# A change to a kernel

A Trainium2 kernel in Tile. Each change is traced through the code before it is run; then its result is given, and at the end why.

## The inputs

From the reference program:

~~~python
D_MODEL = 2048
BATCH = 1
SEQ = 512
DEPTH = 1
CHUNK = 64
HEAD_DIM = 128
N_HEADS_SB = 8
N_HEADS_FOX = 8
W_SB = N_HEADS_SB * HEAD_DIM
W_FOX = N_HEADS_FOX * HEAD_DIM
MIX_WIDTH = W_SB + W_FOX
IN_COLS = 3 * W_SB + 3 * W_FOX + N_HEADS_FOX
D_FF = 4 * D_MODEL
Q_BLOCK = 128
EPS = 1e-6
kernel_name = "hybrid_stickbreaking_fox_block"
_drawn_inputs = setup_inputs
def setup_inputs(seed: int = 0) -> dict:
    key = jax.random.key(seed)
    ks = jax.random.split(key, 12)
    f32 = jnp.float32
    x = jax.random.normal(ks[0], (BATCH, SEQ, D_MODEL), f32)
    g_attn = 1.0 + 0.05 * jax.random.normal(ks[1], (DEPTH, D_MODEL), f32)
    w_in = jax.random.normal(ks[2], (DEPTH, D_MODEL, IN_COLS), f32) * D_MODEL ** -0.5
    b_f = jax.random.uniform(ks[3], (DEPTH, N_HEADS_FOX), f32, 1.0, 4.0)
    g_out_sb = 1.0 + 0.05 * jax.random.normal(ks[4], (DEPTH, W_SB), f32)
    g_out_fox = 1.0 + 0.05 * jax.random.normal(ks[5], (DEPTH, W_FOX), f32)
    w_out = jax.random.normal(ks[6], (DEPTH, MIX_WIDTH, D_MODEL), f32) * MIX_WIDTH ** -0.5
    g_mlp = 1.0 + 0.05 * jax.random.normal(ks[7], (DEPTH, D_MODEL), f32)
    w_up = jax.random.normal(ks[8], (DEPTH, D_MODEL, D_FF), f32) * D_MODEL ** -0.5
    w_down = jax.random.normal(ks[9], (DEPTH, D_FF, D_MODEL), f32) * D_FF ** -0.5
    g_final = 1.0 + 0.05 * jax.random.normal(ks[10], (D_MODEL,), f32)
    return {"x": x, "g_attn": g_attn, "w_in": w_in, "b_f": b_f,
            "g_out_sb": g_out_sb, "g_out_fox": g_out_fox, "w_out": w_out,
            "g_mlp": g_mlp, "w_up": w_up, "w_down": w_down, "g_final": g_final}
def setup_inputs(seed=0):
    import zlib
    import numpy as np
    out = dict(_drawn_inputs(seed))
    spreads = {}
    factors = {}
    for name, (base, spread) in spreads.items():
        noise = np.random.default_rng([zlib.crc32(name.encode()), seed]).standard_normal(out[name].shape)
        drawn = base * np.exp(spread * noise) if base else spread * noise
        out[name] = __import__('jax').numpy.asarray(drawn.astype(out[name].dtype))
    for name, factor in factors.items():
        out[name] = (out[name] * factor).astype(out[name].dtype)
    return out
~~~

## The kernel

This version passes the check below. Parts that the changes do not touch are left out, as marked.

~~~python
from contextlib import ExitStack
import concourse.bass as bass
import concourse.tile as tile
from concourse import mybir
from concourse._compat import with_exitstack
from concourse.masks import make_identity
F32 = mybir.dt.float32
F32R = mybir.dt.float32r
AF = mybir.ActivationFunctionType
ALU = mybir.AluOpType
PSUM = bass.MemoryType.PSUM
P = 128
NT = 512
TB = NT // P
D = 2048
KC = D // P
NH = 8
DFF = 4 * D
EPS = 1e-6
SCALE = P ** -0.5
NEG = -1.0e30
WSB = NH * P
O1 = 6 * WSB
NU = DFF // P // 2
OFF_Q = [896, 1024, 512, 0]
OFF_T = [0, 512, 1024, 896]
@with_exitstack
def block_kernel(ctx, tc, x, g_attn, w_in, b_f, g_out_sb, g_out_fox, w_out, g_mlp, w_up, w_down, g_final, y):
    nc = tc.nc
    pe, act, dve, pool, sp = nc.tensor, nc.scalar, nc.vector, nc.gpsimd, nc.sync
    x = x[0]
    y = y[0]
    w_in, w_out, w_up, w_down = w_in[0], w_out[0], w_up[0], w_down[0]
    cp = ctx.enter_context(tc.tile_pool(name="const", bufs=1))
    wp = ctx.enter_context(tc.tile_pool(name="w", bufs=3))
    cp.tile([P, 96], F32, name="pad0")
    pad = ctx.enter_context(tc.tile_pool(name="pad", bufs=1, side="right"))
    pad.tile([P, 120], F32, name="pad2")
    up_cm = tc.tile_pool(name="u", bufs=1, side="right")
    up = up_cm.__enter__()
    dp = ctx.enter_context(tc.tile_pool(name="dp", bufs=1, space=bass.MemoryType.DRAM))
    acc_cm = tc.tile_pool(name="acc", bufs=4, space=PSUM)
    acc = acc_cm.__enter__()
    lows = [None]
    def split(hi, lo, src, scale=None):
        if scale is None:
            ins = act.copy(hi, src)
            lows[0] = dve.tensor_tensor(lo, src, hi.bitcast(F32), op=ALU.subtract)
        else:
            ins = act.mul(hi, src, scale)
            dve.scalar_tensor_tensor(lo, src, scale, hi.bitcast(F32), op0=ALU.mult, op1=ALU.subtract)
        return ins
    more_parts, turn = [], [0]
    def hi_lo(n):
        turn[0] += 1
        i = turn[0] % (3 + len(more_parts))
        if i >= 3:
            return [w[:, :n] for w in more_parts[i - 3]()]
        return [wp.tile([P, 2 * NT], F32R, tag=f"w{c}", name=f"w{c}")[:, :n] for c in "hl"]
    def load_w(src, a, b):
        raw = wp.tile([P, a, b], F32, tag="wraw", name="wraw")
        src = src if isinstance(src, list) else [src]
        for i, r in enumerate(src):
            n = b // len(src)
            sp.dma_start(raw[:, :, i * n:(i + 1) * n], r)
        out = []
        per = min(a, 2 * NT // b)
        for i in range(0, a, per):
            hi, lo = (w.rearrange("p (a b) -> p a b", a=per) for w in hi_lo(per * b))
            split(hi, lo, raw[:, i:i + per, :])
            out += [(hi[:, j, :], lo[:, j, :]) for j in range(per)]
        return out
    def mm3(out, sh, sl, mh, ml, first, last):
        pe.matmul(out, sh, mh, start=first, stop=False, skip_group_check=True)
        pe.matmul(out, sh, ml, start=False, stop=False, skip_group_check=True)
        pe.matmul(out, sl, mh, start=False, stop=last, skip_group_check=True)
    def rsqrt(out, v, a, b):
        act.activation(a, v, AF.Ln)
        act.activation(a, a, AF.Exp, scale=-0.5)
        dve.scalar_tensor_tensor(b, a, -0.5, v, op0=ALU.mult, op1=ALU.mult)
        dve.tensor_tensor(b, b, a, op=ALU.mult)
        dve.scalar_tensor_tensor(out, b, 1.5, a, op0=ALU.add, op1=ALU.mult)
    def row_rstd(ss, name):
        v = cp.tile([P, TB], F32, name=name + "v")
        dve.tensor_reduce(v, ss, axis=mybir.AxisListType.X, op=ALU.add)
        dve.tensor_scalar(v, v, 1.0 / D, EPS, op0=ALU.mult, op1=ALU.add)
        a = cp.tile([P, TB], F32, name=name + "a")
        b = cp.tile([P, TB], F32, name=name + "b")
        rsqrt(v, v, a, b)
        return v
    def along_free(trp, r, wide):
        for t in range(TB):
            dve.tensor_copy(wide[:, t * P:(t + 1) * P], r[:, t:t + 1].to_broadcast([P, P]))
        ps = trp.tile([P, NT], F32, tag="tr", name="trb")
        for t in range(TB):
            pe.transpose(ps[:, t * P:(t + 1) * P], wide[:, t * P:(t + 1) * P], ident)
        return ps
    def u_tile(c):
        return tuple(up.tile([P, NT], F32R, tag=f"u{p}{c}", name=f"u{p}") for p in "hl")
    ident = cp.tile([P, P], F32, name="ident")
    make_identity(nc, ident)
    g_rows = cp.tile([KC, P], F32, name="g_rows")
    act.dma_start(g_rows, g_attn[0].rearrange("(h p) -> h p", p=P))
    act.preload_act_table_set("natural_log_exp_and_others")
    g_in = cp.tile([P, KC], F32, name="g_in")
    g_rest = cp.tile([P, KC + 2 * NH], F32, name="g_rest")
    g_up, g_sb, g_fx = g_rest[:, :KC], g_rest[:, KC:KC + NH], g_rest[:, KC + NH:]
    bf = cp.tile([P, NH], F32, name="bf")
    cp.tile([P, 16], F32, name="pad1")
    sums = cp.tile([P, TB, 4], F32, name="ss1")
    ss1, last_sum, before_last = sums[:, :, :2], sums[:, 0, 2:3], sums[:, 1, 2:3]
    ss2 = cp.tile([P, TB, 4], F32, name="ss2")
    ss3 = cp.tile([P, TB, 4], F32, name="ss3")
    mixp_cm = tc.tile_pool(name="mix", bufs=1, side="right")
    mixp = mixp_cm.__enter__()
    mixed = mixp.tile([P, 2 * NH, NT], F32, name="mixed")
    with (
        tc.tile_pool(name="hp", bufs=1) as hp,
        tc.tile_pool(name="att", bufs=1, side="right") as at,
    ):
        utri = at.tile([P, P], F32R, name="utri")
        onesr = at.tile([P, P], F32R, name="onesr")
        hH = hp.tile([P, KC, NT], F32R, name="hH")
        hL = hp.tile([P, KC, NT], F32R, name="hL")
        xq = x.rearrange("(t p) c -> p t c", p=P)
        def transpose_x(k, trp):
            c, i = divmod(k, 4)
            ps = trp.tile([P, NT], F32, tag="tr", name="tr")
            for t in range(TB):
                pe.transpose(ps[:, t * P:(t + 1) * P], mixed[:, 4 * c + t, i * P:(i + 1) * P], ident)
            return split(hH[:, k, :], hL[:, k, :], ps, g_in[:, k:k + 1])
        def accumulate_v(c0, m, steps, prepare=None, more=None):
            per = NT // m
            banks = [acc.tile([P, NT], F32, tag="acc", name="accv") for _ in range(2 if more is not None else TB // per)]
            if more is not None:
                banks += [more.tile([P, NT], F32, tag="more", name="accm") for _ in range(2)]
            ps = [banks[t // per][:, t % per * m:(t % per + 1) * m] for t in range(TB)]
            k1 = 0
            for step in steps:
                k0, k1 = k1, k1 + step
                if prepare is not None:
                    prepare(k0, step)
                w = load_w([w_in[k0 * P:(k0 + step) * P, c:c + m // len(c0)].rearrange("(a p) c -> p a c", p=P) for c in c0],
                           step, m)
                for t in range(TB):
                    ts = slice(t * P, (t + 1) * P)
                    for i in range(step):
                        k = k0 + i
                        mm3(ps[t], hH[:, k, ts], hL[:, k, ts], *w[i], k == 0 and t % per == 0, k == KC - 1)
            return ps
        def take_v(ps, pairs=1):
            vs = [tuple(at.tile([P, TB, 2 * P], F32R, tag=f"v{c}", name=f"v{c}", bufs=3) for c in "hl") for _ in range(pairs)]
            for t in range(TB):
                for i, (vh, vl) in enumerate(vs):
                    split(vh[:, t, :], vl[:, t, :], ps[t][:, i * 2 * P:(i + 1) * 2 * P], r1[:, t:t + 1])
            return vs
        def project_q(c0, c, rb):
            ps = acc.tile([P, NT], F32, tag="acc", name="accq")
            step = 8
            for k0 in range(0, KC, step):
                w = load_w(w_in[k0 * P:(k0 + step) * P, c0:c0 + P].rearrange("(a p) c -> p a c", p=P), step, P)
                for i in range(step):
                    k = k0 + i
                    mm3(ps, *w[i], hH[:, k, :], hL[:, k, :], k == 0, k == KC - 1)
            f = at.tile([P, NT], F32, tag="uh4", name="qf")
# ... lines 166 to 169 left out
        def wide(name, dt=F32):
            return at.tile([P, 1280], dt, tag=name, name=name)
        def scores(q, k):
            s = atp.tile([P, 1536], F32, tag="s", name="s")
            for i in (3, 2, 0, 1):
                n = (i + 1) * P
                qs = slice(i * P, (i + 1) * P)
                mm3(s[:, OFF_Q[i]:OFF_Q[i] + n], q[0][:, qs], q[1][:, qs], k[0][:, :n], k[1][:, :n], i != 0, True)
            return s[:, :1280]
        def rows(w):
            return [w[:, OFF_Q[i]:OFF_Q[i] + (i + 1) * P] for i in range(TB)]
        def causal(w, op, fill):
            for d, n in ((w[:, P:1280].rearrange("p (a b) -> p a b", b=384)[:, :, 256:], 3), (w[:, 896:1024], 1)):
                pool.affine_select(out=d, in_=d, compare_op=op, fill=fill, base=0,
                                   pattern=[[0, n], [-1, P]] if n > 1 else [[-1, P]], channel_multiplier=1)
        def weigh(h, v, hc, w, gv, left=2):
            pt = atp.tile([P, 1536], F32, tag="s", name="pt")
# ... lines 187 to 193 left out
            if left == 0:
                oq = atp.tile([P, 1536], F32, tag="s", name="oq")
                o, q = oq[:, :NT], oq[:, NT:2 * NT]
            else:
                o, q = atp.tile([P, NT], F32, tag="o", name="o"), None
# ... lines 199 to 202 left out
            if left == 0:
                os_, ra = (at.tile([P, NT], F32, name=f"{c}_last") for c in ("os", "ra"))
            else:
                os_ = at.tile([P, NT], F32, tag="ul4", name="os")
                ra = at.tile([P, NT], F32, tag="uh5", name="ra")
            if left == 1:
                n1 = at.tile([P, 2 * NT], F32, tag="vh", name="n1", bufs=3)
                n2 = at.tile([P, 2 * NT], F32R, tag="vl", name="n2", bufs=3)
# ... lines 211 to 217 left out
            if q is None:
                q = atp.tile([P, NT], F32, tag="o", name="ssq")
# ... lines 220 to 238 left out
        def attend_fox(h, v, hc, q, k):
            ck = atp.tile([P, NT], F32, tag="o", name="ck")
            pe.matmul(ck, nsel[:, h, :], ckT, start=True, stop=True)
            cb = at.tile([P, NT], F32, tag="ul5", name="cb")
# ... lines 243 to 248 left out
            ml = at.tile([P, P], F32, tag="ml", name="ml")
# ... lines 250 to 260 left out
        order = [NH + h for h in (6, 7, 0, 1, 2, 3, 4, 5)] + list(range(NH))
        def v_columns(h):
            return 2 * WSB + h * P if h < NH else o0 + 2 * WSB + (h - NH) * P
        with tc.tile_pool(name="tr0", bufs=2, space=PSUM) as trp:
            def columns(out, v, n):
                ps = trp.tile([P, NT], F32, tag="tr", name="trg")
                pe.transpose(ps[:, :n], v, ident[:n, :n])
                dve.tensor_copy(out, ps[:, :n])
            def column_vectors(out, *rows):
                n = sum(r.shape[0] for r in rows)
                v = at.tile([n, P], F32, tag="rows", name="rows")
                i = 0
                for r in rows:
                    act.dma_start(v[i:i + r.shape[0], :], r)
                    i += r.shape[0]
                columns(out, v, n)
            X_AT = {0: 1, 1: 1, 2: 2, 4: 2, 6: 2, 8: 4, 12: 4}
# ... lines 278 to 298 left out
            psr = along_free(trp, r1, at.tile([P, NT], F32, tag="uh4", name="rw"))
            rb = at.tile([P, NT], F32, name="rb")
            rbq = at.tile([P, NT], F32, name="rbq")
            act.copy(rb, psr)
            act.mul(rbq, psr, SCALE)
            s = at.tile([P, P], F32, tag="uh5", name="tri")
# ... lines 305 to 307 left out
            one = at.tile([P, P], F32, tag="ul5", name="one")
            pool.memset(one, 1.0)
            dve.tensor_copy(onesr, one)
            nsel = at.tile([P, NH, P], F32R, name="nsel")
# ... lines 312 to 317 left out
        with tc.tile_pool(name="attp", bufs=1, space=PSUM) as atp:
            fl = at.tile([P, TB, NH], F32, name="fl")
            chl = at.tile([P, TB, P], F32, name="chl")
            pool.memset(chl, 0.0)
            cr = at.tile([P, TB, NH], F32R, name="cr")
            cq = at.tile([P, TB, NH], F32, name="cq")
            lf = at.tile([P, TB, 2 * NH], F32R, name="lf")
            fe = at.tile([P, TB, NH], F32, name="fe")
# ... lines 326 to 333 left out
            cps = atp.tile([P, TB, 2 * NH], F32, tag="o", name="cps")
# ... lines 335 to 343 left out
            cT = atp.tile([P, NT], F32, tag="o", name="cT")
            for t in range(TB):
                pe.transpose(cT[:, t * P:(t + 1) * P], chl[:, t, :], ident)
            ckT = at.tile([P, NT], F32R, name="ckT")
            act.copy(ckT, cT)
            for n in range(0, 2 * NH, 2):
                def project(i):
                    h = order[n + i]
                    e = (o0 if h >= NH else 0) + h % NH * P
                    return project_q(e, 2 * i, rbq), project_q(e + WSB, 2 * i + 1, rb)
                def attend(i, qk):
                    h = order[n + i]
                    with tc.high_priority():
                        (attend_fox if h >= NH else attend_sb)(h % NH, v, i, *qk)
                qk = [project(0), project(1)]
                if n == 2 * NH - 2:
# ... lines 360 to 366 left out
    form = ctx.enter_context(tc.tile_pool(name="form", bufs=1, reuse_waits="tile"))
    F = {p: tuple(form.tile([P, KC // 2, 2 * P], F32R, tag=f"f{c}{p}", name=f"f{c}{p}") for c in "hl") for p in range(1, 8)}
    sm = ctx.enter_context(tc.tile_pool(name="sm", bufs=2, reuse_waits="tile"))
    xp_cm = tc.tile_pool(name="xp", bufs=1, reuse_waits="tile")
    xp = xp_cm.__enter__()
    trp_cm = tc.tile_pool(name="tr1", bufs=4, space=PSUM, reuse_waits="tile")
    trp = trp_cm.__enter__()
    xd = [dp.tile([P, TB, NT], F32, name=f"xd{n}") for n in range(4)]
    def a_form(p, c, out, s=None):
        a11, a21, a12, a22 = (c[:, :, i, j:j + 2 * P] for i in range(2) for j in (0, 2 * P))
        s = a22 if s is None else s
        if p == 5:
            dve.tensor_tensor(s, a21, a22, op=ALU.add)
        if p == 6:
            dve.tensor_tensor(s, s, a11, op=ALU.subtract)
        if p == 7:
            dve.tensor_tensor(a21, a11, a21, op=ALU.subtract)
        if p == 3:
            dve.tensor_tensor(a12, a12, s, op=ALU.subtract)
        split(*out, {1: a11, 2: a12, 5: s, 6: s, 4: a22, 7: a21, 3: a12}[p])
    A_ORDER = (1, 4, 5, 6, 2, 7, 3)
    for n in range(4):
        ns = slice(n * NT, (n + 1) * NT)
        ps = [acc.tile([P, NT], F32, tag="acc", name="acco") for _ in range(TB)]
        x2 = xp.tile([P, TB, NT], F32, tag="x2", name="x2")
        for k0 in range(0, 2 * NH, 2):
            e0 = order[k0]
            w = load_w(w_out[e0 * P:(e0 + 2) * P, ns].rearrange("(a p) c -> p a c", p=P), 2, NT)
            ms = []
            for i in range(2):
                ms.append(u_tile((k0 + i) % 4))
                split(*ms[i], mixed[:, e0 + i, :])
            if k0 == 4:
                sp.dma_start(x2, xq[:, :, ns])
            for t in range(TB):
                ts = slice(t * P, (t + 1) * P)
                for i in range(2):
                    mm3(ps[t], ms[i][0][:, ts], ms[i][1][:, ts], *w[i], k0 + i == 0, k0 + i == 2 * NH - 1)
        for t in range(TB):
            dve.tensor_tensor(x2[:, t, :], x2[:, t, :], ps[t], op=ALU.add)
        hr = xp.tile([P, 2, 2, NT], F32, tag="hr", name="hr")
        for i in range(4):
            tr = trp.tile([P, NT], F32, tag="tr", name="tr1")
            for t in range(TB):
                pe.transpose(tr[:, t * P:(t + 1) * P], x2[:, t, i * P:(i + 1) * P], ident)
            k = 4 * n + i
            act.mul(hr[:, i // 2, i % 2, :], tr, g_up[:, k:k + 1])
        sp.dma_start(xd[n], x2)
        s12 = xp.tile([P, 2, 2 * P], F32, tag="s12", name="s12")
        for p in (1, 5, 6, 2, 7, 4, 3):
            if n == 3 and p == 4:
                break
            a_form(p, hr, [f[:, 2 * n:2 * n + 2, :] for f in F[p]], s12)
        for t in range(TB):
            junk = xp.tile([P, NT], F32, tag="junk", name="junk")
            act.activation(junk, x2[:, t, :], AF.Square, accum_out=ss2[:, t, n:n + 1])
    mixp_cm.__exit__(None, None, None)
    up_cm.__exit__(None, None, None)
    trp_cm.__exit__(None, None, None)
    acc_cm.__exit__(None, None, None)
    rw = ctx.enter_context(tc.tile_pool(name="rw", bufs=5, side="right", reuse_waits="tile"))
    ups_cm = tc.tile_pool(name="ups", bufs=2, space=PSUM, reuse_waits="tile")
    ups = ups_cm.__enter__()
    mps_cm = tc.tile_pool(name="mps", bufs=1, space=PSUM, side="right", reuse_waits="tile")
    mps = mps_cm.__enter__()
    M1 = [mps.tile([P, 2, NT], F32, name="m1_0")]
    GROUPS = [(0, 3), (3, 3)] + [(u, 4) for u in range(6, NU - 2, 4)]
    ufd, at_unit = {}, {}
    for u0, n in GROUPS:
        ufd[u0, n] = {p: dp.tile([P, 2, n, 2 * P], F32, name=f"ufd{p}_{u0}") for p in range(1, 8)}
        for j in range(n):
            at_unit[u0 + j] = (u0, n), j
    usd = [dp.tile([P, 2, 2, NT], F32, name=f"usd{u}") for u in range(2)]
    class Unit:
        def __init__(self, u):
            self.u = u
            cols = slice(2 * u * P, 2 * (u + 1) * P)
            rows_ = w_up.rearrange("(a i p) f -> i p a f", i=2, p=P)
            if u == 0:
                self.b = [[wp.tile([P, KC // 2, P], F32, tag="wraw", name="wq") for _ in range(2)] for _ in range(1)]
                for j in range(2):
                    sp.dma_start(self.b[0][j], rows_[0][:, :, j * P:(j + 1) * P])
            else:
                self.b = []
            for i in range(len(self.b), 2):
                raw = rw.tile([P, KC // 2, 2 * P], F32, tag="rw", name="wu")
                sp.dma_start(raw, rows_[i][:, :, cols])
                self.b.append([raw[:, :, j * P:(j + 1) * P] for j in range(2)])
            self.A, self.B, self.C = (ups.tile([P, NT], F32, tag=c, name=f"ps{c}")[:, :2 * P] for c in "abc")
        def product(self, p):
            if p == 2:
                if self.u % 2 == 0:
                    hidden[0] = sg[0].tile([P, 2, 2, NT], F32, tag="c", name="c", bufs=2)
                self.pair = hidden[0]
                self.c = hidden[0][:, self.u % 2]
            (b11, b12), (b21, b22) = self.b
            if p == 5:
                dve.tensor_tensor(b11, b12, b11, op=ALU.subtract)
            if p == 6:
                dve.tensor_tensor(b11, b22, b11, op=ALU.subtract)
            if p == 4:
                dve.tensor_tensor(b21, b21, b11, op=ALU.subtract)
            if p == 7:
                dve.tensor_tensor(b12, b22, b12, op=ALU.subtract)
            hi, lo = (w.rearrange("p (a b) -> p a b", b=P) for w in hi_lo(2 * NT))
            split(hi, lo, {1: b11, 2: b21, 5: b11, 6: b11, 4: b21, 7: b12, 3: b22}[p])
            ps = {1: self.A, 6: self.A, 7: self.A, 4: self.A, 2: self.B, 5: self.C, 3: self.C}[p]
            for a in range(KC // 2):
                mm3(ps, hi[:, a, :], lo[:, a, :], F[p][0][:, a, :], F[p][1][:, a, :], a == 0 and p in (1, 2, 5), a == KC // 2 - 1)
            t1, t2 = slice(0, 2 * P), slice(2 * P, NT)
            if p in (1, 6, 7):
                self.m = sm.tile([P, 2 * P], F32, tag="m6" if p == 6 else "m", name=f"s{p}", bufs=2 if p == 6 else 1)
                act.copy(self.m, self.A)
                if p == 6:
                    self.m6 = self.m
                if p == 1:
                    self.m1 = self.m
            if p == 7:
                dve.tensor_tensor(self.c[:, 1, t2], self.m, self.C, op=ALU.add)
            if p == 2:
                dve.tensor_tensor(self.c[:, 0, t1], self.m1, self.B, op=ALU.add)
            if p == 4:
                act.copy(self.c[:, 0, t2], self.A)
            if p == 3:
                dve.tensor_tensor(self.c[:, 1, t1], self.m6, self.C, op=ALU.add)
                act.activation(self.c, self.c, AF.Relu)
                act.activation(self.c, self.c, AF.Square)
    def store_form(p, c, u):
        st = wp.tile([P, 2, 2, 2 * P], F32R, tag="wraw", name="st")
        a_form(p, c, (st[:, 0], st[:, 1]))
        (g0, j0), (g1, j1) = (at_unit[u + i] for i in range(2))
        if g0 == g1:
            sp.dma_start(ufd[g0][p][:, :, j0:j0 + 2, :], st.bitcast(F32))
        else:
            for i, (g, j) in enumerate(((g0, j0), (g1, j1))):
                sp.dma_start(ufd[g][p][:, :, j, :], st[:, :, i, :].bitcast(F32))
    def store_last(u, h):
        st = wp.tile([P, 2, NT], F32R, tag="wraw", name="su")
        split(st[:, 0], st[:, 1], hidden[0][:, u, h])
        sp.dma_start(usd[u][:, :, h, :], st.bitcast(F32))
    ORDER = (1, 5, 2, 6, 3, 7, 4)
    UF_AT = dict(zip(ORDER, (1, 5, 6, 2, 7, 4, 3)))
    SUM_AT = dict(zip(ORDER[1:], (1, 5, 6, 2, 7, 4)))
    QUADS = [[2, 3], [4, 7]]
    M, uf = {}, {}
    def x2(t, n):
        return M[QUADS[t // 2][n // 2]][:, t % 2, n % 2, :]
    def load_uf(p, group):
        uf[p] = form.tile([P, 2, group[1], 2 * P], F32R, tag=f"fh{UF_AT[p]}", name=f"uf{p}")
        sp.dma_start(uf[p].bitcast(F32), ufd[group][p])
    def load_b(group, db):
        u0, n = group
        rows_ = w_down[2 * u0 * P:2 * (u0 + n) * P].rearrange("(u s p) c -> s p u c", s=2, p=P)
        b = []
        for s in range(2):
            for j in range(2):
                t_ = rw.tile([P, n, NT], F32, tag="rw", name="wd")
                c0 = j * 2 * NT + db * NT
                sp.dma_start(t_, rows_[s][:, :, c0:c0 + NT])
                b.append(t_)
        return b
    def second(p, b, db, n, first):
        b11, b12, b21, b22 = b
        if p == 5:
            dve.tensor_tensor(b11, b12, b11, op=ALU.subtract)
        if p == 6:
            dve.tensor_tensor(b11, b22, b11, op=ALU.subtract)
        if p == 4:
            dve.tensor_tensor(b21, b21, b11, op=ALU.subtract)
        if p == 7:
            dve.tensor_tensor(b12, b22, b12, op=ALU.subtract)
        src = {1: b11, 2: b21, 5: b11, 6: b11, 4: b21, 7: b12, 3: b22}[p]
        ps = M1[db] if p == 1 else dps.tile([P, 2, NT], F32, tag="dps", name="accd")
        for u0 in range(0, n, 2):
            m = min(2, n - u0)
            hi, lo = (w.rearrange("p (a b) -> p a b", a=m) for w in hi_lo(m * NT))
            split(hi, lo, src[:, u0:u0 + m, :])
            for t in range(2):
                ts = slice(t * P, (t + 1) * P)
                for u in range(m):
                    mm3(ps[:, t, :], uf[p][:, 0, u0 + u, ts], uf[p][:, 1, u0 + u, ts], hi[:, u, :], lo[:, u, :],
                        u0 + u == 0 and (first or p != 1), u0 + u == n - 1)
        if p == 1:
            return
        if first:
            if p not in M:
                M[p] = form.tile([P, 2, 2, NT], F32, tag=f"fl{SUM_AT[p]}", name=f"m{p}")
            act.copy(M[p][:, :, db, :], ps)
        else:
            dve.tensor_tensor(M[p][:, :, db, :], M[p][:, :, db, :], ps, op=ALU.add)
    def add_residual(p, db):
        t0, j = {2: (0, 0), 3: (0, 1), 4: (1, 0), 7: (1, 1)}[p]
        r = wp.tile([P, 2, NT], F32, tag="wraw", name="xr")
        sp.dma_start(r, xd[2 * j + db][:, 2 * t0:2 * t0 + 2, :])
        for t in range(2):
            act.mul(r[:, t], r[:, t], v2[:, 2 * t0 + t:2 * t0 + t + 1])
        dve.tensor_tensor(M[p][:, :, db, :], M[p][:, :, db, :], r, op=ALU.add)
        if p == 7:
            dve.tensor_tensor(M[4][:, :, db, :], M[4][:, :, db, :], r, op=ALU.subtract)
    v2 = cp.tile([P, TB], F32, name="v2")
    dve.tensor_reduce(v2, ss2, axis=mybir.AxisListType.X, op=ALU.add)
    dve.tensor_scalar(v2, v2, 1.0 / D, EPS, op0=ALU.mult, op1=ALU.add)
    ev = cp.tile([P, TB], F32, name="ev")
    dve.scalar_tensor_tensor(ev, v2, EPS, v2, op0=ALU.mult, op1=ALU.mult)
    def parts_at(pool_, tag):
        t_ = pool_.tile([P, 2, 2 * NT], F32R, tag=tag, name="wx")
        return [t_[:, 0], t_[:, 1]]
    hidden = {}
    todo, sg = [], []
    old = None
    for u in range(NU + 1):
        new = Unit(u) if u < NU else None
# ... lines 579 to 584 left out
        for i, (who, p) in enumerate(((new, 1), (old, 4), (new, 5), (new, 6), (old, 3), (new, 2), (new, 7))):
            if who is None:
                continue
            who.product(p)
            if u == 0 and p == 6:
                for q in (4, 3):
                    a_form(q, hr, [f[:, 6:, :] for f in F[q]], s12)
                xp_cm.__exit__(None, None, None)
                hx = ctx.enter_context(tc.tile_pool(name="hx", bufs=1, reuse_waits="tile"))
                more_parts.append(lambda: parts_at(hx, "hx"))
                sg_cm = tc.tile_pool(name="sg", bufs=1, reuse_waits="tile")
                sg.append(sg_cm.__enter__())
# ... lines 597 to 602 left out
    mps2_cm = tc.tile_pool(name="mps2", bufs=1, space=PSUM, side="right", reuse_waits="tile")
    M1.append(mps2_cm.__enter__().tile([P, 2, NT], F32, name="m1_1"))
    dps_cm = tc.tile_pool(name="dps", bufs=2, space=PSUM, reuse_waits="tile")
# ... lines 606 to 608 left out
    def last_weights(n, at_):
        raw = rw.tile([P, 4, NT], F32, tag="rw", name="wl")
        f = 2 * (NU - 2)
        sp.dma_start(raw, w_down[f * P:(f + 4) * P, n * NT:(n + 1) * NT].rearrange("(a p) c -> p a c", p=P))
        for u in range(2):
            t_ = at_[u]([P, 2, 2, NT], f"ws{n}_{u}")
            ws[n, u] = (t_[:, 0], t_[:, 1])
            split(t_[:, 0], t_[:, 1], raw[:, 2 * u:2 * u + 2, :])
    def in_form(p):
        return lambda shape, name: form.tile(shape, F32R, tag=f"fh{UF_AT[p]}", name=name)
    def last_hidden(u, *tiles):
        us[u] = []
        for i in range(2):
            t_ = tiles[i]([P, 2, NT], f"us{u}_{i}")
            sp.dma_start(t_.bitcast(F32), usd[u][:, :, i, :])
            us[u].append((t_[:, 0], t_[:, 1]))
# ... lines 625 to 627 left out
    for g, group in enumerate(GROUPS):
        last = g == len(GROUPS) - 1
        for db in range(2):
            if last and db == 1:
                in_w = lambda shape, name: wp.tile(shape, F32R, tag="wraw", name=name)
                last_hidden(0, in_w, in_w)
                last_weights(0, [lambda shape, name, i=i: spare.tile(shape, F32R, name=name) for i in range(2)])
# ... lines 635 to 646 left out
        if g == 1:
            sg_cm.__exit__(None, None, None)
            spare = ctx.enter_context(tc.tile_pool(name="spare", bufs=1, reuse_waits="tile"))
    last_low = lows[0]
    both = form.tile([P, 2, 2, NT], F32R, tag=f"fh{UF_AT[1]}", name="us1")
    last_hidden(1, *(lambda shape, name, i=i: both[:, i] for i in range(2)))
    def closing(db, *sums):
        for o, a, b_ in sums:
            dve.tensor_tensor(*(M1[db] if i == 1 else M[i][:, :, db, :] for i in (o, a, b_)), op=ALU.add)
    def last_product(t, n, pool_, tag):
        ts = slice(t * P, (t + 1) * P)
        ps = pool_.tile([P, NT], F32, tag=tag, name="acce")
        parts = [slice(0, NT)] if (t, n) != (TB - 1, 3) else [slice(0, 2 * P), slice(2 * P, NT)]
        for j, cols in enumerate(parts):
# ... lines 661 to 665 left out
        for j, cols in enumerate(parts):
            x2_ = x2(t, n)[:, cols]
            ins = dve.tensor_tensor(x2_, x2_, ps[:, cols], op=ALU.add)
            junk = spare.tile([P, NT], F32, tag="junk", name="junk3")
# ... lines 670 to 677 left out
    def mean_square(t, tile):
        v, c = tile, 4 if t < TB - 1 else 3
        dve.tensor_reduce(v, ss3[:, t, :c], axis=mybir.AxisListType.X, op=ALU.add)
        dve.tensor_scalar(v, v, 1.0 / D, ev[:, t:t + 1], op0=ALU.mult, op1=ALU.add)
    def last_row(t):
        v, a, b_ = (cp.tile([P, 1], F32, name=f"{c}3{t}") for c in "vab")
# ... lines 684 to 692 left out
        rows_ = y[t * P:(t + 1) * P]
# ... lines 694 to 721 left out
    tps = ctx.enter_context(tc.tile_pool(name="tps", bufs=4, space=PSUM, reuse_waits="tile"))
    acc = ctx.enter_context(tc.tile_pool(name="acc2", bufs=4, space=PSUM, reuse_waits="tile"))
    gf = form.tile([P, D], F32, tag="fl3", name="gf")
    sp.dma_start(gf, g_final.unsqueeze(0).to_broadcast([P, D]))
    act.mul(gf, gf, -0.5)
    last_piece = spare.tile([P, NT], F32, name="last")
# ... lines 728 to 731 left out
    for db in range(2):
# ... lines 733 to 742 left out
_INS = ["x", "g_attn", "w_in", "b_f", "g_out_sb", "g_out_fox", "w_out", "g_mlp", "w_up", "w_down", "g_final"]
_OUTS = [((1, 512, 2048), "float32")]
def kernel(**inputs):
# ... lines 746 to 752 left out
    for name in _INS:
        a = _np.ascontiguousarray(inputs[name])
        arrays[f"in_{name}_dram"] = a
        args.append(nc.dram_tensor(f"in_{name}_dram", a.shape, _mybir.dt.from_np(a.dtype), kind="ExternalInput").ap())
    for i, (shape, dtype) in enumerate(_OUTS):
        dt = _mybir.dt.from_np(_np.dtype(dtype))
        args.append(nc.dram_tensor(f"out_{i}_dram", shape, dt, kind="ExternalOutput").ap())
# ... lines 760 to 765 left out
~~~

## The check

Each version is built for the chip and then run in the instruction-level simulator with its race detector on. The run must end, and the outputs must be finite and agree with the reference within bounds. A version can fail by a data race, a semaphore race, a deadlock, NaN or inf, wrong values, a read of memory that it has not written, or a refusal by the build. The simulator fills memory that was never written with NaN and refuses most reads of bytes that still belong to an earlier tile. Tile gives a tile its slot at its first write; tiles of one tag take their slots in the order in which the code first writes them, while other ready work may be reordered; a deadlock over slots is found when the kernel is built. The race detector takes semaphore waits and drains, with what follows from them, as order. Queue order serves between TensorE's matmuls and transposes, except in the row-tile case below; on another engine it does not order a compute instruction's write after an earlier compute instruction's read, whatever the distance. It also counts as data races, when nothing orders them, two engines on one PSUM bank and 32-partition quadrant, reads included; two matmuls from different row tiles of one tiling mode into one bank and quadrant; and two Pool instructions in which different Q7 cores both read or both write the same 16 partitions, the cores being counted from each operand's start partition. A wait on an engine's compute instruction covers its earlier compute instructions. Most reads of SBUF or PSUM bytes last written under another tensor's name are refused, padding included.

## Change 1, to the kernel above

~~~diff
--- before.py
+++ after.py
@@ -36,6 +36,9 @@
     cp.tile([P, 96], F32, name="pad0")
     pad = ctx.enter_context(tc.tile_pool(name="pad", bufs=1, side="right"))
     pad.tile([P, 120], F32, name="pad2")
+    mixp_cm = tc.tile_pool(name="mix", bufs=1, side="right")
+    mixp = mixp_cm.__enter__()
+    mixed = mixp.tile([P, 2 * NH, NT], F32, name="mixed")
     up_cm = tc.tile_pool(name="u", bufs=1, side="right")
     up = up_cm.__enter__()
     dp = ctx.enter_context(tc.tile_pool(name="dp", bufs=1, space=bass.MemoryType.DRAM))
@@ -111,24 +114,22 @@
     ss1, last_sum, before_last = sums[:, :, :2], sums[:, 0, 2:3], sums[:, 1, 2:3]
     ss2 = cp.tile([P, TB, 4], F32, name="ss2")
     ss3 = cp.tile([P, TB, 4], F32, name="ss3")
-    mixp_cm = tc.tile_pool(name="mix", bufs=1, side="right")
-    mixp = mixp_cm.__enter__()
-    mixed = mixp.tile([P, 2 * NH, NT], F32, name="mixed")
+    wsums = dp.tile([P, NH, 4, 2 * NT], F32, name="wsums")
     with (
         tc.tile_pool(name="hp", bufs=1) as hp,
         tc.tile_pool(name="att", bufs=1, side="right") as at,
     ):
         utri = at.tile([P, P], F32R, name="utri")
         onesr = at.tile([P, P], F32R, name="onesr")
-        hH = hp.tile([P, KC, NT], F32R, name="hH")
-        hL = hp.tile([P, KC, NT], F32R, name="hL")
+        h4 = [[hp.tile([P, 4, NT], F32R, name=f"h{c}{i}") for c in "HL"] for i in range(KC // 4)]
+        hH, hL = ([h4[k // 4][c][:, k % 4, :] for k in range(KC)] for c in range(2))
         xq = x.rearrange("(t p) c -> p t c", p=P)
         def transpose_x(k, trp):
             c, i = divmod(k, 4)
             ps = trp.tile([P, NT], F32, tag="tr", name="tr")
             for t in range(TB):
                 pe.transpose(ps[:, t * P:(t + 1) * P], mixed[:, 4 * c + t, i * P:(i + 1) * P], ident)
-            return split(hH[:, k, :], hL[:, k, :], ps, g_in[:, k:k + 1])
+            return split(hH[k], hL[k], ps, g_in[:, k:k + 1])
         def accumulate_v(c0, m, steps, prepare=None, more=None):
             per = NT // m
             banks = [acc.tile([P, NT], F32, tag="acc", name="accv") for _ in range(2 if more is not None else TB // per)]
@@ -146,7 +147,7 @@
                     ts = slice(t * P, (t + 1) * P)
                     for i in range(step):
                         k = k0 + i
-                        mm3(ps[t], hH[:, k, ts], hL[:, k, ts], *w[i], k == 0 and t % per == 0, k == KC - 1)
+                        mm3(ps[t], hH[k][:, ts], hL[k][:, ts], *w[i], k == 0 and t % per == 0, k == KC - 1)
             return ps
         def take_v(ps, pairs=1):
             vs = [tuple(at.tile([P, TB, 2 * P], F32R, tag=f"v{c}", name=f"v{c}", bufs=3) for c in "hl") for _ in range(pairs)]
@@ -161,7 +162,7 @@
                 w = load_w(w_in[k0 * P:(k0 + step) * P, c0:c0 + P].rearrange("(a p) c -> p a c", p=P), step, P)
                 for i in range(step):
                     k = k0 + i
-                    mm3(ps, *w[i], hH[:, k, :], hL[:, k, :], k == 0, k == KC - 1)
+                    mm3(ps, *w[i], hH[k], hL[k], k == 0, k == KC - 1)
             f = at.tile([P, NT], F32, tag="uh4", name="qf")
             dve.tensor_tensor(f, ps, rb, op=ALU.mult)
             hi, lo = u_tile(c)
@@ -346,6 +347,16 @@
                 pe.transpose(cT[:, t * P:(t + 1) * P], chl[:, t, :], ident)
             ckT = at.tile([P, NT], F32R, name="ckT")
             act.copy(ckT, cT)
+            def sums_of_weights(m):
+                b = mixed[:, :NH].rearrange("p (q a) n -> p q (a n)", a=2)
+                sp.dma_start(b.rearrange("p (s j) c -> p s j c", s=2),
+                             w_out[2 * m * P:2 * (m + 1) * P].rearrange("(s p) (j c) -> p s j c", s=2, j=2))
+                b11, b12, b21, b22 = (b[:, i] for i in range(4))
+                dve.tensor_tensor(b11, b12, b11, op=ALU.subtract)
+                dve.tensor_tensor(b12, b22, b12, op=ALU.subtract)
+                dve.tensor_tensor(b22, b22, b11, op=ALU.subtract)
+                dve.tensor_tensor(b21, b21, b22, op=ALU.subtract)
+                sp.dma_start(wsums[:, m], b)
             for n in range(0, 2 * NH, 2):
                 def project(i):
                     h = order[n + i]
@@ -356,6 +367,9 @@
                     with tc.high_priority():
                         (attend_fox if h >= NH else attend_sb)(h % NH, v, i, *qk)
                 qk = [project(0), project(1)]
+                if n < NH:
+                    sums_of_weights(n)
+                    sums_of_weights(n + 1)
                 if n == 2 * NH - 2:
                     vs = take_v(accumulate_v([v_columns(order[n])], 2 * P, [4] * 4))
                 elif n % 4 == 2:
@@ -364,13 +378,24 @@
                 v = vs.pop(0)
                 for i in range(2):
                     attend(i, qk[i])
+    up_cm.__exit__(None, None, None)
+    acc_cm.__exit__(None, None, None)
     form = ctx.enter_context(tc.tile_pool(name="form", bufs=1, reuse_waits="tile"))
-    F = {p: tuple(form.tile([P, KC // 2, 2 * P], F32R, tag=f"f{c}{p}", name=f"f{c}{p}") for c in "hl") for p in range(1, 8)}
+    A_ORDER = (1, 4, 5, 6, 2, 7, 3)
+    G_ORDER = (1, 5, 6, 2, 7, 3, 4)
+    ROOMS = [f"f{c}{p}" for c in "hl" for p in A_ORDER]
+    G = {p: [form.tile([P, NH, 2 * P], F32R, tag=ROOMS[2 * i + c], name=f"g{p}") for c in range(2)]
+         for i, p in enumerate(G_ORDER)}
+    F = {p: [None, None] for p in A_ORDER}
+    def f_parts(p, a):
+        t_ = F[p][a // 2 % 2]
+        return [t_[:, c, a // 4 * 2 + a % 2, :] for c in range(2)]
+    PAIRS = (0, 1, 4, 5, 6, 7, 2, 3)
     sm = ctx.enter_context(tc.tile_pool(name="sm", bufs=2, reuse_waits="tile"))
     xp_cm = tc.tile_pool(name="xp", bufs=1, reuse_waits="tile")
     xp = xp_cm.__enter__()
-    trp_cm = tc.tile_pool(name="tr1", bufs=4, space=PSUM, reuse_waits="tile")
-    trp = trp_cm.__enter__()
+    ops = ExitStack()
+    trp = ops.enter_context(tc.tile_pool(name="tr1", bufs=2, space=PSUM, side="right", reuse_waits="tile"))
     xd = [dp.tile([P, TB, NT], F32, name=f"xd{n}") for n in range(4)]
     def a_form(p, c, out, s=None):
         a11, a21, a12, a22 = (c[:, :, i, j:j + 2 * P] for i in range(2) for j in (0, 2 * P))
@@ -384,81 +409,18 @@
         if p == 3:
             dve.tensor_tensor(a12, a12, s, op=ALU.subtract)
         split(*out, {1: a11, 2: a12, 5: s, 6: s, 4: a22, 7: a21, 3: a12}[p])
-    A_ORDER = (1, 4, 5, 6, 2, 7, 3)
-    for n in range(4):
-        ns = slice(n * NT, (n + 1) * NT)
-        ps = [acc.tile([P, NT], F32, tag="acc", name="acco") for _ in range(TB)]
-        x2 = xp.tile([P, TB, NT], F32, tag="x2", name="x2")
-        for k0 in range(0, 2 * NH, 2):
-            e0 = order[k0]
-            w = load_w(w_out[e0 * P:(e0 + 2) * P, ns].rearrange("(a p) c -> p a c", p=P), 2, NT)
-            ms = []
-            for i in range(2):
-                ms.append(u_tile((k0 + i) % 4))
-                split(*ms[i], mixed[:, e0 + i, :])
-            if k0 == 4:
-                sp.dma_start(x2, xq[:, :, ns])
-            for t in range(TB):
-                ts = slice(t * P, (t + 1) * P)
-                for i in range(2):
-                    mm3(ps[t], ms[i][0][:, ts], ms[i][1][:, ts], *w[i], k0 + i == 0, k0 + i == 2 * NH - 1)
-        for t in range(TB):
-            dve.tensor_tensor(x2[:, t, :], x2[:, t, :], ps[t], op=ALU.add)
-        hr = xp.tile([P, 2, 2, NT], F32, tag="hr", name="hr")
-        for i in range(4):
-            tr = trp.tile([P, NT], F32, tag="tr", name="tr1")
-            for t in range(TB):
-                pe.transpose(tr[:, t * P:(t + 1) * P], x2[:, t, i * P:(i + 1) * P], ident)
-            k = 4 * n + i
-            act.mul(hr[:, i // 2, i % 2, :], tr, g_up[:, k:k + 1])
-        sp.dma_start(xd[n], x2)
-        s12 = xp.tile([P, 2, 2 * P], F32, tag="s12", name="s12")
-        for p in (1, 5, 6, 2, 7, 4, 3):
-            if n == 3 and p == 4:
-                break
-            a_form(p, hr, [f[:, 2 * n:2 * n + 2, :] for f in F[p]], s12)
-        for t in range(TB):
-            junk = xp.tile([P, NT], F32, tag="junk", name="junk")
-            act.activation(junk, x2[:, t, :], AF.Square, accum_out=ss2[:, t, n:n + 1])
-    mixp_cm.__exit__(None, None, None)
-    up_cm.__exit__(None, None, None)
-    trp_cm.__exit__(None, None, None)
-    acc_cm.__exit__(None, None, None)
-    rw = ctx.enter_context(tc.tile_pool(name="rw", bufs=5, side="right", reuse_waits="tile"))
-    ups_cm = tc.tile_pool(name="ups", bufs=2, space=PSUM, reuse_waits="tile")
-    ups = ups_cm.__enter__()
-    mps_cm = tc.tile_pool(name="mps", bufs=1, space=PSUM, side="right", reuse_waits="tile")
-    mps = mps_cm.__enter__()
-    M1 = [mps.tile([P, 2, NT], F32, name="m1_0")]
-    GROUPS = [(0, 3), (3, 3)] + [(u, 4) for u in range(6, NU - 2, 4)]
-    ufd, at_unit = {}, {}
-    for u0, n in GROUPS:
-        ufd[u0, n] = {p: dp.tile([P, 2, n, 2 * P], F32, name=f"ufd{p}_{u0}") for p in range(1, 8)}
-        for j in range(n):
-            at_unit[u0 + j] = (u0, n), j
-    usd = [dp.tile([P, 2, 2, NT], F32, name=f"usd{u}") for u in range(2)]
     class Unit:
         def __init__(self, u):
             self.u = u
             cols = slice(2 * u * P, 2 * (u + 1) * P)
             rows_ = w_up.rearrange("(a i p) f -> i p a f", i=2, p=P)
-            if u == 0:
-                self.b = [[wp.tile([P, KC // 2, P], F32, tag="wraw", name="wq") for _ in range(2)] for _ in range(1)]
-                for j in range(2):
-                    sp.dma_start(self.b[0][j], rows_[0][:, :, j * P:(j + 1) * P])
-            else:
-                self.b = []
-            for i in range(len(self.b), 2):
+            self.b = []
+            for i in range(2):
                 raw = rw.tile([P, KC // 2, 2 * P], F32, tag="rw", name="wu")
                 sp.dma_start(raw, rows_[i][:, :, cols])
                 self.b.append([raw[:, :, j * P:(j + 1) * P] for j in range(2)])
-            self.A, self.B, self.C = (ups.tile([P, NT], F32, tag=c, name=f"ps{c}")[:, :2 * P] for c in "abc")
-        def product(self, p):
-            if p == 2:
-                if self.u % 2 == 0:
-                    hidden[0] = sg[0].tile([P, 2, 2, NT], F32, tag="c", name="c", bufs=2)
-                self.pair = hidden[0]
-                self.c = hidden[0][:, self.u % 2]
+            self.A = None
+        def parts(self, p):
             (b11, b12), (b21, b22) = self.b
             if p == 5:
                 dve.tensor_tensor(b11, b12, b11, op=ALU.subtract)
@@ -470,9 +432,23 @@
                 dve.tensor_tensor(b12, b22, b12, op=ALU.subtract)
             hi, lo = (w.rearrange("p (a b) -> p a b", b=P) for w in hi_lo(2 * NT))
             split(hi, lo, {1: b11, 2: b21, 5: b11, 6: b11, 4: b21, 7: b12, 3: b22}[p])
+            return hi, lo
+        def multiply(self, p, parts):
+            hi, lo = parts
+            if self.A is None:
+                self.C, self.B, self.A = (ups.tile([P, NT], F32, tag=c, name=f"ps{c}")[:, :2 * P] for c in "cba")
             ps = {1: self.A, 6: self.A, 7: self.A, 4: self.A, 2: self.B, 5: self.C, 3: self.C}[p]
-            for a in range(KC // 2):
-                mm3(ps, hi[:, a, :], lo[:, a, :], F[p][0][:, a, :], F[p][1][:, a, :], a == 0 and p in (1, 2, 5), a == KC // 2 - 1)
+            for a in PAIRS:
+                mm3(ps, hi[:, a, :], lo[:, a, :], *f_parts(p, a), a == PAIRS[0] and p in (1, 2, 5), a == PAIRS[-1])
+        def product(self, p):
+            self.multiply(p, self.parts(p))
+            self.finish(p)
+        def finish(self, p):
+            if p == 2:
+                if self.u % 2 == 0:
+                    hidden[0] = sg[0].tile([P, 2, 2, NT], F32, tag="c", name="c", bufs=2)
+                self.pair = hidden[0]
+                self.c = hidden[0][:, self.u % 2]
             t1, t2 = slice(0, 2 * P), slice(2 * P, NT)
             if p in (1, 6, 7):
                 self.m = sm.tile([P, 2 * P], F32, tag="m6" if p == 6 else "m", name=f"s{p}", bufs=2 if p == 6 else 1)
@@ -491,6 +467,120 @@
                 dve.tensor_tensor(self.c[:, 1, t1], self.m6, self.C, op=ALU.add)
                 act.activation(self.c, self.c, AF.Relu)
                 act.activation(self.c, self.c, AF.Square)
+    aps, cps, bps = (ops.enter_context(tc.tile_pool(name=f"{c}ps", bufs=1, space=PSUM, reuse_waits="tile")) for c in "acb")
+    A, C, B = (q.tile([P, 2, NT], F32, name=f"acco{c}") for c, q in zip("acb", (aps, cps, bps)))
+    S_OF = xp.tile([P, NH, 2 * P], F32, tag="hr1", name="s12")
+    out_rows = w_out.rearrange("(m s p) c -> s p m c", s=2, p=P)
+    def g_form(p, m0, m1):
+        a_form(p, mixed[:, 2 * m0:2 * m1].rearrange("p (m s) n -> p m s n", s=2), [g[:, m0:m1, :] for g in G[p]], S_OF[:, m0:m1, :])
+    def out_piece(p, db, m0):
+        raw = wp.tile([P, 2, NT], F32, tag="wraw", name="wo")
+        cols = slice(db * NT, (db + 1) * NT)
+        if p in (1, 2, 3):
+            i, j = {1: (0, 0), 2: (1, 0), 3: (1, 1)}[p]
+            sp.dma_start(raw, out_rows[i][:, m0:m0 + 2, j * 2 * NT:(j + 1) * 2 * NT][:, :, cols])
+        else:
+            sp.dma_start(raw, wsums[:, m0:m0 + 2, {5: 0, 7: 1, 4: 2, 6: 3}[p], cols])
+        hi, lo = (w.rearrange("p (a b) -> p a b", a=2) for w in hi_lo(2 * NT))
+        split(hi, lo, raw)
+        ps = {2: B, 5: C, 3: C}.get(p, A)
+        for t in range(2):
+            ts = slice(t * P, (t + 1) * P)
+            for i in range(2):
+                mm3(ps[:, t, :], G[p][0][:, m0 + i, ts], G[p][1][:, m0 + i, ts], hi[:, i, :], lo[:, i, :],
+                    m0 + i == 4 and p in (1, 5, 2), m0 + i == 3)
+    hr, x2 = [None, None], {}
+    def begin(t, j, db):
+        x2[t, j] = xp.tile([P, 2, NT], F32, tag="x2", name="x2", bufs=3)
+        sp.dma_start(x2[t, j], xq[:, 2 * t:2 * t + 2, (2 * j + db) * NT:(2 * j + db + 1) * NT])
+    def take(p):
+        for q, ps in {1: [((0, 0), A)], 5: [((1, 1), C)], 6: [((0, 1), A)], 2: [((0, 0), B)], 7: [((1, 1), A)],
+                      3: [((0, 1), C)], 4: [((1, 0), A)]}[p]:
+            for t in range(2) if p == 4 else [slice(0, 2)]:
+                dve.tensor_tensor(x2[q][:, t, :], x2[q][:, t, :], ps[:, t, :], op=ALU.add)
+    def turn_quarter(t0, j, db):
+        n = 2 * j + db
+        x_ = x2[t0, j]
+        if hr[j] is None:
+            hr[j] = xp.tile([P, 2, 2, NT], F32, tag=f"hr{j}", name="hr")
+        for a in range(2):
+            tr = trp.tile([P, 2, 2 * P], F32, tag="tr", name="tr1")
+            for i in range(2):
+                for t in range(2):
+                    pe.transpose(tr[:, i, t * P:(t + 1) * P], x_[:, t, (2 * a + i) * P:(2 * a + i + 1) * P], ident)
+            for i in range(2):
+                k = 4 * n + 2 * a + i
+                act.mul(hr[j][:, a, i, t0 * 2 * P:(t0 + 1) * 2 * P], tr[:, i, :], g_up[:, k:k + 1])
+        sp.dma_start(xd[n][:, 2 * t0:2 * t0 + 2, :], x_)
+        squares.append((t0, n, x_))
+    squares = []
+    def take_squares():
+        t0, n, x_ = squares.pop(0)
+        for t in range(2):
+            act.activation(x_[:, t, :], x_[:, t, :], AF.Square, accum_out=ss2[:, 2 * t0 + t, n:n + 1])
+    def left_form(p, db, j):
+        if F[p][db] is None:
+            F[p][db] = form.tile([P, 2, 4, 2 * P], F32R, tag=f"f{'hl'[db]}{p}", name=f"f{p}")
+        a_form(p, hr[j], [F[p][db][:, c, 2 * j:2 * j + 2, :] for c in range(2)])
+    for db in range(2):
+        begin(0, 0, db)
+        if db == 0:
+            for p in (1, 5):
+                g_form(p, 4, 8)
+                g_form(p, 0, 2)
+                for m0 in (4, 6, 0):
+                    out_piece(p, db, m0)
+            for p in (6, 2, 3, 7, 4):
+                g_form(p, 4, 8)
+                g_form(p, 0, 2)
+            for p in (1, 5, 6, 2, 3, 7, 4):
+                g_form(p, 2, 4)
+            mixp_cm.__exit__(None, None, None)
+            rw = ctx.enter_context(tc.tile_pool(name="rw", bufs=5, side="right", reuse_waits="tile"))
+        for i, p in enumerate(G_ORDER):
+            for m0 in (2,) if db == 0 and p in (1, 5) else (4, 6, 0, 2):
+                out_piece(p, db, m0)
+            if p == 1:
+                begin(1, 1, db)
+            if p == 5:
+                begin(0, 1, db)
+            if p == 7:
+                begin(1, 0, db)
+            take(p)
+            if db == 1:
+                for q in A_ORDER[2 * i:2 * i + 2]:
+                    for j in range(2):
+                        left_form(q, 0, j)
+                if p == 2:
+                    hr = [None, None]
+            if len(squares) > 0 and p != 4:
+                take_squares()
+            if p in (2, 7, 3):
+                turn_quarter(*{2: (0, 0), 7: (1, 1), 3: (0, 1)}[p], db)
+            if db == 1 and p == 6:
+                units = [Unit(u) for u in range(2)]
+            if db == 1 and p == 3:
+                for q in (1, 2):
+                    for j in range(2):
+                        left_form(q, 1, j)
+                for q in (4, 5, 6):
+                    left_form(q, 1, 1)
+        if db == 1:
+            begun = [units[0].parts(1), units[0].parts(2)]
+        turn_quarter(1, 0, db)
+    ops.close()
+    ups_cm = tc.tile_pool(name="ups", bufs=2, space=PSUM, reuse_waits="tile")
+    ups = ups_cm.__enter__()
+    mps_cm = tc.tile_pool(name="mps", bufs=1, space=PSUM, side="right", reuse_waits="tile")
+    mps = mps_cm.__enter__()
+    M1 = [mps.tile([P, 2, NT], F32, name="m1_0")]
+    GROUPS = [(0, 3), (3, 3)] + [(u, 4) for u in range(6, NU - 2, 4)]
+    ufd, at_unit = {}, {}
+    for u0, n in GROUPS:
+        ufd[u0, n] = {p: dp.tile([P, 2, n, 2 * P], F32, name=f"ufd{p}_{u0}") for p in range(1, 8)}
+        for j in range(n):
+            at_unit[u0 + j] = (u0, n), j
+    usd = [dp.tile([P, 2, 2, NT], F32, name=f"usd{u}") for u in range(2)]
     def store_form(p, c, u):
         st = wp.tile([P, 2, 2, 2 * P], F32R, tag="wraw", name="st")
         a_form(p, c, (st[:, 0], st[:, 1]))
@@ -574,8 +664,29 @@
     hidden = {}
     todo, sg = [], []
     old = None
+    for p in (1, 2):
+        units[0].multiply(p, begun[p - 1])
+    units[0].finish(1)
+    begun.append(units[1].parts(1))
+    left_form(4, 1, 0)
+    left_form(5, 1, 0)
+    units[1].multiply(1, begun[2])
+    left_form(6, 1, 0)
+    for p in (7, 3):
+        left_form(p, 1, 1)
+        left_form(p, 1, 0)
+    while squares:
+        take_squares()
+    xp_cm.__exit__(None, None, None)
+    hx = ctx.enter_context(tc.tile_pool(name="hx", bufs=1, reuse_waits="tile"))
+    more_parts.append(lambda: parts_at(hx, "hx"))
+    sg_cm = tc.tile_pool(name="sg", bufs=1, reuse_waits="tile")
+    sg.append(sg_cm.__enter__())
+    units[0].finish(2)
+    units[1].finish(1)
+    units[1].product(2)
     for u in range(NU + 1):
-        new = Unit(u) if u < NU else None
+        new = None if u == NU else units[u] if u < 2 else Unit(u)
         if u == NU - 1:
             for p in ORDER:
                 load_uf(p, GROUPS[0])
@@ -583,17 +694,9 @@
         if new is None:
             second(1, b_first, 0, GROUPS[0][1], True)
         for i, (who, p) in enumerate(((new, 1), (old, 4), (new, 5), (new, 6), (old, 3), (new, 2), (new, 7))):
-            if who is None:
+            if who is None or who is new and u < 2 and p in (1, 2):
                 continue
             who.product(p)
-            if u == 0 and p == 6:
-                for q in (4, 3):
-                    a_form(q, hr, [f[:, 6:, :] for f in F[q]], s12)
-                xp_cm.__exit__(None, None, None)
-                hx = ctx.enter_context(tc.tile_pool(name="hx", bufs=1, reuse_waits="tile"))
-                more_parts.append(lambda: parts_at(hx, "hx"))
-                sg_cm = tc.tile_pool(name="sg", bufs=1, reuse_waits="tile")
-                sg.append(sg_cm.__enter__())
             if todo and i in (0, 2, 4, 5):
                 store_form(*todo.pop(0))
             if p == 3 and who.u % 2 == 1 and who.u < NU - 2:
~~~

### Trace

1. Hunks in order.
- `mix` and `mixed` move below `u` on the right SBUF stack.
- `wsums` is a new DRAM tile. `hH`/`hL` become lists over eight `[P,4,NT]` tiles.
- `sums_of_weights(m)` stages rows of `w_out` in `mixed[:, :NH]` during the first four passes.
- `u` and `acc` close early. `G` and `F` share the `form` tags `fh*`/`fl*` through `ROOMS`.
- `xp` now holds `x2` (bufs 3), `hr0` and `hr1`. `ops` holds four PSUM pools.
- The out projection becomes seven products over two `db`. `Unit` is split into `parts`, `multiply` and `finish`.
- `ss2` is filled through a `squares` queue, with a final drain loop placed after `todo, sg = [], []`.
- Units 0 and 1 start early. `xp` closes and `hx`/`sg` open before the unit loop.

2. Does staging in `mixed[:, :NH]` collide with heads? `order` begins 14,15,8,...,13, so passes n=0,2,4,6 are all fox heads, which belong to `mixed[:, NH:]`. Heads 0 to 7 come at n≥8. The calls give m=0..7, each once. The bodies of attend_fox and attend_sb are partly left out. The earlier content of those bytes, x, is read by `transpose_x`, and Tile tracks that read. Clean on the printed lines.

3. Are the sums right? b11 becomes b12-b11 (p5), b12 becomes b22-b12 (p7), b22 becomes b22-b12+b11 (p6), and b21 becomes b21 minus that (p4). The stored indices 0,1,3,2 match `{5: 0, 7: 1, 4: 2, 6: 3}`. The same formulas stand in `Unit.parts`. `out_rows` pairs row block 2m+s with `mixed` head 2m+s.

4. Order inside `g_form`: s is `S_OF`; the order is 1,5, then 6,2,3,7,4. Product 3 overwrites a12 after 2 has read it and needs s from 6, which precedes it. `S_OF` has tag `hr1`; its last use comes before the first `turn_quarter` writes `hr[1]`. Both are 8 KiB.

5. PSUM in `ops`: `tr1` takes 2 banks, and `aps`, `cps`, `bps` take 2 each, 8 in all. Start falls on m=4 for p in (1,5,2), once per `t`, and each `t` is its own 2 KiB bank, so one group's bit clearing does not hit another. For db=0 the early pieces 4,6,0 and the later 2 make each sum complete. `take` gives (0,0)=P1+P2, (1,1)=P5+(P1+P6+P7), (0,1)=(P1+P6)+(P5+P3), (1,0)=P1+P6+P7+P4, as `finish` combines them. After `ops.close()`, `ups` (6) and `mps` (2) make 8.

6. Slots of `x2`, three. a00, a11, a01 fill them, and a10 (begin at p=7) needs a00 back. The square on a00 is traced later in that same pass, but it depends on nothing of a10, so it may be scheduled first. b00 needs a11 (squared at p=3). b11 needs a01, squared at db=1 p=1 without using b11. b01 needs a10, squared at p=5. No cycle.

7. `ROOMS`: G1 sits in fh1,fh4; G5 in fh5,fh6; G6 in fh2,fh7; G2 in fh3,fl1; G7 in fl4,fl5; G3 in fl6,fl2; G4 in fl7,fl3. `left_form(q,0,j)` takes fh1,fh4 after p1, fh5,fh6 after p5, fh2,fh7 after p6 and fh3 after p2: each is free by then. At p=3 the second half takes fl1,fl2,fl4,fl5,fl6, also free; fl7 and fl3 come after p=4. Index: A=4j+2db+a, and `f_parts` picks half A//2%2=db and column A//4*2+A%2=2j+a. Correct.

8. Partial `hr[0]` at db=1, p=3: only token half 0 is present. `left_form(1,1,0)` and `(2,1,0)` read a11 and a12, both columns 0 to 255. The others for j=0 come after `turn_quarter(1,0,1)`. The order 4 before 5 is kept.

9. SBUF peak in bytes: w 36864 (taking `wraw` as 4 KiB), form 114688, sm 3072, xp 12288+16384=28672, rw 40960, sum 224256. Earlier: w, form, sm, xp 20480, mix 32768, u 16384, also 224256. Const adds about 1888 plus small vectors, pad 480, unchanged. Total near 227200, the same as before.

10. `sm` tag `m` has one buffer. `units[0].finish(1)` writes it, `finish(2)` reads it, then `units[1].finish(1)` takes it. In code order this is fine. `begun` holds two of three `wh`/`wl` slots, the third goes to `units[1].parts(1)`, and all are consumed before the fourth.

11. Is every column of `ss2` written before it is read? Appends and pops:
- db=0: p=2 appends (0,n=0). p=7 pops it and appends (1,n=2). p=3 pops that and appends (0,n=2). p=4 is excluded by `p != 4`. The tail appends (1,n=0).
- db=1: p=1 pops (0,2). p=5 pops (1,0). p=6 is empty. p=2 appends (0,1). p=7 pops it and appends (1,3). p=3 pops that and appends (0,3). p=4 is skipped. The tail appends (1,1).

Left in the queue are (0,n=3) and (1,n=1): `ss2[:, 0:2, 3]` and `ss2[:, 2:4, 1]`.

12. Where does the rest drain? `while squares: take_squares()` stands after `hidden = {}` and `todo, sg = [], []`. The reader `dve.tensor_reduce(v2, ss2, axis=mybir.AxisListType.X, op=ALU.add)` stands earlier, right after `add_residual`, and no hunk moves it. In the old code all sixteen squares preceded it. Tile derives dependencies from trace order, so the later squares become writes that must follow this read, rather than producers for it. The reduce therefore reads four unwritten [P,1] columns.

13. Could something have filled them? `ss2` is a const tile with one buffer. No printed line memsets it, and its only writer is `accum_out=ss2[:, ...]`. Its bytes in the lowest pool belong to no earlier tile, so no refusal over another tile's data applies; the bytes hold the fill, NaN. Each token row t has one unwritten column, so `v2` is NaN in all four columns. `ev` follows, `add_residual` multiplies by `v2`, and `mean_square` adds `ev`, so the output is NaN throughout.

14. Weighing: formulas, slots, banks and space close on the printed lines. The late drain of `squares` is certain on every schedule, since the read is ordered ahead of the writes. The first sign is the NaN in `v2`. It could also be named a read of unwritten memory, but the fill makes it surface as NaN. Forecast: the run fails with NaN.

Verdict before the run: it produces NaN or inf (chance of passing: 4 in 100).

### Result

The version read memory that it had not written, or went out of bounds.

~~~text
RuntimeError: Attempt to read data for sbuf tensor ss2_91 (id: 13) accessed memory that's partially uninitialized
~~~

## Trying a fix

Steps 11 and 12 found it: `ss2_91` is the tile `ss2`, partially uninitialized because `tensor_reduce(v2, ss2, ...)` precedes the final drain. A repair must place that reduce after the drain. Moving the reader with its dependents keeps the deferred squares where the change put them.

~~~diff
--- before.py
+++ after.py
@@ -654,9 +654,4 @@
         if p == 7:
             dve.tensor_tensor(M[4][:, :, db, :], M[4][:, :, db, :], r, op=ALU.subtract)
-    v2 = cp.tile([P, TB], F32, name="v2")
-    dve.tensor_reduce(v2, ss2, axis=mybir.AxisListType.X, op=ALU.add)
-    dve.tensor_scalar(v2, v2, 1.0 / D, EPS, op0=ALU.mult, op1=ALU.add)
-    ev = cp.tile([P, TB], F32, name="ev")
-    dve.scalar_tensor_tensor(ev, v2, EPS, v2, op0=ALU.mult, op1=ALU.mult)
     def parts_at(pool_, tag):
         t_ = pool_.tile([P, 2, 2 * NT], F32R, tag=tag, name="wx")
@@ -678,4 +673,9 @@
     while squares:
         take_squares()
+    v2 = cp.tile([P, TB], F32, name="v2")
+    dve.tensor_reduce(v2, ss2, axis=mybir.AxisListType.X, op=ALU.add)
+    dve.tensor_scalar(v2, v2, 1.0 / D, EPS, op0=ALU.mult, op1=ALU.add)
+    ev = cp.tile([P, TB], F32, name="ev")
+    dve.scalar_tensor_tensor(ev, v2, EPS, v2, op0=ALU.mult, op1=ALU.mult)
     xp_cm.__exit__(None, None, None)
     hx = ctx.enter_context(tc.tile_pool(name="hx", bufs=1, reuse_waits="tile"))
~~~

Eight entries of `squares`, two rows each, now write all sixteen columns before the reduce. `add_residual` and `mean_square` look up `v2` and `ev` only when called, after the new place. The same two small tiles stay in `cp`, so the space total is unchanged. The new order adds no slot wait. The remaining risk is a later fault in the reordered unit products that the stopped run hid; the printed slots and indices close, so a pass is likely. Chance of passing: 86 in 100.

The patched version passed the check.

The run confirms that the moved reader now finds `ss2` complete, and that no second fault behind the refusal fails the check; the patched version was not run on a chip. The patch cures the fault, and the early units and late squares of the change stay. It gives up only the earlier place of the `v2` and `ev` work in code order. Moving the drain loop up ahead of the reduce would order the pair as well, but would take back the late squares. The calls of `add_residual` and `mean_square` stand in lines left out, so the try's claim that they come after the new place rests on those lines. The pass bears it out, since a call before `v2` or `ev` is bound would stop the build.

## Why change 1 failed

The rule that decides the case is that a read is ordered against the writes traced before it, and a write traced after it waits for it. The code's order gives the two places, and the check's text gives the refusal of a read of unwritten memory. Before the change every square was traced inside `for n in range(4)`, ahead of the reduce. A chip would be harmed too (not run): the sums would take whatever those bytes held, so every row's `v2` could be wrong.

The trace in hindsight. The cause was right, but the outcome named was NaN, whereas the run stopped at a refused read. Steps 11 and 12 decided it, and both hold when recounted, as do 226624 bytes for the listed tiles in step 9 and the rooms in step 7.

Step 13 is false where it says "`v2` is NaN in all four columns" and "the output is NaN throughout", and step 14 where it says "The first sign is the NaN in `v2`", "the fill makes it surface as NaN" and "the run fails with NaN": the read itself was refused, so no NaN reached `v2` or an output. Step 2 rested partly on left-out bodies of attend_fox and attend_sb. The patched version keeps the staging of step 2 and the slots, rooms and banks of steps 5 to 9, and it passed, which settles those doubts for the check.

To carry over. When work is deferred into a queue, replay the pushes and pops to the end, and check that every reader of the results, including unmoved lines outside the diff, is traced after the pops that write what it reads.
